# A change to a kernel

A Trainium2 kernel in raw Bass. Each change is traced through the code before it is run; then its result is given, and at the end why.

## The inputs

From the reference program:

~~~python
D_MODEL = 1024
BATCH = 1
SEQ = 2048
DEPTH = 1
DEC_BATCH = 1
DEC_SEQ = 512
PAST_LEN = 128
MIX_WIDTH = D_MODEL
RET_WIDTH = MIX_WIDTH // 2
RET_HEADS = 4
RET_DK = RET_WIDTH // RET_HEADS
RET_DV = RET_WIDTH // RET_HEADS
RET_CHUNK = 128
MLA_HEADS = 8
MLA_D_NOPE = 64
MLA_D_ROPE = 32
MLA_D_V = (MIX_WIDTH - RET_WIDTH) // MLA_HEADS
MLA_Q_LORA = D_MODEL // 4
MLA_KV_LORA = D_MODEL // 8
MLA_BLOCK_Q = 128
N_EXPERTS = 16
EXPERT_FF = D_MODEL
EC_CAPACITY_FACTOR = 2
ROPE_BASE = 10000.0
LN_EPS = 1e-5
RMS_EPS = 1e-6
DN_ALPHA = (2.0 * DEPTH) ** 0.25
DN_BETA = (8.0 * DEPTH) ** -0.25
IN_COLS = 4 * RET_WIDTH + MLA_Q_LORA + MLA_KV_LORA + MLA_D_ROPE
kernel_name = "hymba_retnet_mla_ec_moe_encoder"
_drawn_inputs = setup_inputs
def setup_inputs(seed: int = 0) -> dict:
    key = jax.random.key(seed)
    ks = jax.random.split(key, 24)
    f32 = jnp.float32
    nrm = lambda k, shape, scale: jax.random.normal(k, shape, f32) * scale
    decay_base = jnp.asarray(np.log(2.0 ** (5 + np.arange(RET_HEADS)) - 1.0), f32)
    return {
        "x_prompt": nrm(ks[0], (BATCH, SEQ, D_MODEL), 1.0),
        "x_sample": nrm(ks[1], (DEC_BATCH, DEC_SEQ, D_MODEL), 1.0),
        "w_in": nrm(ks[2], (DEPTH, D_MODEL, IN_COLS), D_MODEL ** -0.5),
        "ret_decay_fwd": decay_base[None] + nrm(ks[3], (DEPTH, RET_HEADS), 0.1),
        "ret_decay_bwd": decay_base[None] + nrm(ks[4], (DEPTH, RET_HEADS), 0.1),
        "ret_gn_w": 1.0 + nrm(ks[5], (DEPTH, RET_WIDTH), 0.01),
        "mla_q_norm_w": 1.0 + nrm(ks[6], (DEPTH, MLA_Q_LORA), 0.01),
        "mla_w_uq": nrm(ks[7], (DEPTH, MLA_Q_LORA, MLA_HEADS * (MLA_D_NOPE + MLA_D_ROPE)), MLA_Q_LORA ** -0.5),
        "mla_kv_norm_w": 1.0 + nrm(ks[8], (DEPTH, MLA_KV_LORA), 0.01),
        "mla_w_ukv": nrm(ks[9], (DEPTH, MLA_KV_LORA, MLA_HEADS * (MLA_D_NOPE + MLA_D_V)), MLA_KV_LORA ** -0.5),
        "mla_out_norm_w": 1.0 + nrm(ks[10], (DEPTH, MLA_HEADS * MLA_D_V), 0.01),
        "w_out": nrm(ks[11], (DEPTH, MIX_WIDTH, D_MODEL), MIX_WIDTH ** -0.5 * DN_BETA),
        "ln1_w": 1.0 + nrm(ks[12], (DEPTH, D_MODEL), 0.01),
        "ln1_b": nrm(ks[13], (DEPTH, D_MODEL), 0.01),
        "w_router": nrm(ks[14], (DEPTH, D_MODEL, N_EXPERTS), D_MODEL ** -0.5),
        "w_gate": nrm(ks[15], (DEPTH, N_EXPERTS, D_MODEL, EXPERT_FF), D_MODEL ** -0.5),
        "w_up": nrm(ks[16], (DEPTH, N_EXPERTS, D_MODEL, EXPERT_FF), D_MODEL ** -0.5),
        "w_down": nrm(ks[17], (DEPTH, N_EXPERTS, EXPERT_FF, D_MODEL), EXPERT_FF ** -0.5 * DN_BETA),
        "ln2_w": 1.0 + nrm(ks[18], (DEPTH, D_MODEL), 0.01),
        "ln2_b": nrm(ks[19], (DEPTH, D_MODEL), 0.01),
    }
def setup_inputs(seed=0):
    import zlib
    import numpy as np
    out = dict(_drawn_inputs(seed))
    spreads = {}
    factors = {'ret_gn_w': 8.0,
     'mla_q_norm_w': 8.0,
     'mla_kv_norm_w': 7.296,
     'mla_out_norm_w': 8.0,
     'ln1_w': 4.835,
     'ln1_b': 5.082,
     'ln2_w': 5.783,
     'ln2_b': 5.681}
    for name, (base, spread) in spreads.items():
        noise = np.random.default_rng([zlib.crc32(name.encode()), seed]).standard_normal(out[name].shape)
        drawn = base * np.exp(spread * noise) if base else spread * noise
        out[name] = __import__('jax').numpy.asarray(drawn.astype(out[name].dtype))
    for name, factor in factors.items():
        out[name] = (out[name] * factor).astype(out[name].dtype)
    return out
~~~

## The kernel

This version passes the check below. Parts that the changes do not touch are left out, as marked.

~~~python
from contextlib import ExitStack
import concourse.bass as bass
from concourse import mybir
F32 = mybir.dt.float32
F32R = mybir.dt.float32r
BF16 = mybir.dt.bfloat16
F16 = mybir.dt.float16
I32 = mybir.dt.int32
ALU = mybir.AluOpType
ACT = mybir.ActivationFunctionType
AX = mybir.AxisListType.X
P = 128
D = 1024
DK = D // P
SEQ_P, SEQ_S = 2048, 512
T = SEQ_P + SEQ_S
NT = T // P
# ... lines 18 to 20 left out
QL, KVL, KR = 256, 128, 32
LAT = QL + KVL + KR
MH, MN, MV = 8, 64, 64
# ... lines 24 to 28 left out
MSCALE = float(MN + KR) ** -0.5
# ... lines 30 to 35 left out
def wait_from_one(eng, sem, n):
    if isinstance(n, int) and n <= 0:
        return
    eng.wait_ge(sem, n)
def wait_apart(eng, sem, n, passed):
    eng.wait_ge(sem, n).then_inc(passed, 1)
# ... lines 42 to 53 left out
class Core:
# ... lines 55 to 58 left out
    def sem(self, name):
        self.counted.append(self.nc.alloc_semaphore(name))
        return self.counted[-1]
# ... lines 62 to 66 left out
    def free_ended(self, still_waited):
        ended = self.ended + [sem for sem in self.lasting if sem not in still_waited]
        self.lasting = [sem for sem in self.lasting if sem in still_waited]
# ... lines 70 to 86 left out
def split_weights(c, ph, name, src, hi, lo, width, n_stage=2):
    stage = [c.shared[:, width * b:width * (b + 1)] for b in range(n_stage)]
    loaded = [c.sem(f"{name}_loaded{b}") for b in range(n_stage)]
    hi_made, lo_made = c.sem(name + "_hi_made"), c.sem(name + "_lo_made")
    rows = src.rearrange("(k p) n -> k p n", p=P)
    def load(sp, first, past):
        for k in range(first, past):
            wait_from_one(sp, lo_made, k - n_stage + 1)
            sp.dma_start(stage[k % n_stage], rows[k]).then_inc(loaded[k % n_stage], 16)
# ... lines 96 to 104 left out
    return load, make_hi, make_lo, hi_made, lo_made
# ... lines 106 to 108 left out
def retention_forward_phase(c):
# ... lines 110 to 112 left out
    with ExitStack() as ph:
# ... lines 114 to 119 left out
        ident_in, const_in, decays_in = (c.sem(n) for n in ("ident_in", "const_in", "decays_in"))
        ln_steps, log_steps, exps, tables = (c.sem(n) for n in ("ln_steps", "log_steps", "exp_steps", "tables"))
# ... lines 122 to 139 left out
        x_in = [c.sem(f"a_x_in{b}") for b in range(2)]
        rt_in = [c.sem(f"a_rt_in{b}") for b in range(2)]
        rec_out = c.rec_out = [c.lasting_sem(f"a_rec_out{b}") for b in range(2)]
        xT_out = [c.sem(f"a_xT_out{b}") for b in range(2)]
        early_in = c.sem("a_early_in")
# ... lines 145 to 147 left out
        s = {n: c.sem("a_" + n) for n in names}
# ... lines 149 to 168 left out
        with nc.Block(no_gpsimd_drain=True) as block:
# ... lines 170 to 211 left out
            def _(pe):
                def turn(t, b, arrived):
                    pe.wait_ge(x_in[b], arrived)
# ... lines 215 to 220 left out
                def project(t, b, g, bank, done, bank_read):
                    if not isinstance(t, int) or t >= 2:
                        pe.wait_ge(bank_read, t)
                    for k in range(DK):
                        cols = slice(g * RW, (g + 1) * RW)
# ... lines 226 to 279 left out
                def project_first():
                    cols = [slice(g * RW, (g + 1) * RW) for g in range(3)]
# ... lines 282 to 459 left out
def retention_backward_phase(c, latents):
# ... lines 461 to 464 left out
    big = c.big = c.w_then_q.enter_context(nc.sbuf_tensor("w_then_q", [P, DK * W], F32R))
# ... lines 466 to 468 left out
    d["kn"] = nc.dram_tensor("kn", (2, MH * MN, T), F32, kind="Internal").ap()
    d["kr"] = nc.dram_tensor("kr", (2, KR, T), F32, kind="Internal").ap()
    d["qn"] = nc.dram_tensor("qn", (2, MH * MN, T), F32, kind="Internal").ap()
    d["qr"] = nc.dram_tensor("qr", (2, MH * KR, T), F32, kind="Internal").ap()
    d["v"] = nc.dram_tensor("v", (2, NT, P, MH * MV), F32, kind="Internal").ap()
    with ExitStack() as ph:
# ... lines 475 to 483 left out
        rt = [sb(f"rope_kr{b}", [P, 2, KR]) for b in range(4)]
# ... lines 485 to 490 left out
        kr_rot, kr_rot2 = sb("kr_rot", [P, KR]), sb("kr_rot2", [P, KR])
# ... lines 492 to 496 left out
        kr = [sb(f"kr_pair{b}", [KR, 2, P], F32R) for b in range(2)]
# ... lines 498 to 510 left out
        pair = [cq_hi[:, :, 2 * D:T], cq_lo[:, :, 2 * D:T], pair2[:]]
# ... lines 512 to 515 left out
        turned1 = krT[:, 2 * D:T]
# ... lines 517 to 524 left out
        x_in = [c.sem(f"b_x_in{b}") for b in range(2)]
        rt_in = [c.sem(f"b_rt_in{b}") for b in range(4)]
        rec_in = [c.sem(f"b_rec_in{b}") for b in range(2)]
        ret_out = [c.lasting_sem(f"b_ret_out{b}") for b in range(2)]
        raw_in = [c.sem(f"b_raw_in{b}") for b in range(6)]
        kr_out = [c.lasting_sem(f"b_kr_out{b}") for b in range(2)]
        cos_sin_in = [c.sem(f"b_cos_sin_in{b}") for b in range(2)]
# ... lines 532 to 538 left out
        s = {n: c.sem("b_" + n) for n in names}
# ... lines 540 to 544 left out
        at_block = lambda u: slice((3 - u % 4) * P, (4 - u % 4) * P)
# ... lines 546 to 554 left out
        def uq_parts(k, dst):
# ... lines 556 to 558 left out
            for g in range(2):
                hh = h + g
                parts.append((src[:, g, :, 0:MN], dst[:, :, hh * MN:(hh + 1) * MN]))
                for a in range(2):
                    at = 512 + 256 * a + KR * hh
                    parts.append((src[:, g, :, MN + KR * a:MN + KR * (a + 1)], dst[:, :, at:at + KR]))
# ... lines 565 to 590 left out
        with nc.Block(no_gpsimd_drain=True) as block:
            @block.sync
            def _(sp):
# ... lines 594 to 614 left out
                def load_cos_sin(i):
# ... lines 616 to 618 left out
                    cols = slice((NB - 1 - i) * 512, (NB - i) * 512)
                    for a in range(2):
                        for g in range(4):
                            sp.dma_start(cos_sin[b][KR * g:KR * (g + 1), a, :], d["rope_qT"][KR * a:KR * (a + 1), cols]
                                         ).then_inc(cos_sin_in[b], 16)
                def store_pair(u, what):
                    i, step = preps(u)
                    tb = NB - 1 - i
                    cols = slice(tb * 512, (tb + 1) * 512)
# ... lines 628 to 630 left out
                    elif what == "R":
                        dst = d["qr"][:, P * (step // 2):P * (step // 2 + 1), cols].rearrange("a p n -> p a n")
                    else:
                        dst = d["kn" if what == "K" else "qn"][:, P * step:P * (step + 1), cols].rearrange(
# ... lines 635 to 683 left out
            def _(g):
# ... lines 685 to 688 left out
                k_hi, q_hi = cq_hi[:, 1, :], big[:, 0:T]
                KQ, first = MN + KR, slice(0, 512)
                g.dma_start(k_hi[0:MN, :].bitcast(F32), d["kn"][0, 0:MN, :]).then_inc(c.head0_in, 16)
                g.dma_start(k_hi[MN:KQ, :].bitcast(F32), d["kr"][0]).then_inc(c.head0_in, 16)
                wait_stored(g, NT + 1, "Q")
                g.dma_start(q_hi[0:MN, first].bitcast(F32), d["qn"][0, 0:MN, first]).then_inc(c.head0_in, 16)
                wait_stored(g, NT + 2, "R")
                g.dma_start(q_hi[MN:KQ, first].bitcast(F32), d["qr"][0, 0:KR, first]).then_inc(c.head0_in, 16)
            @block.tensor
            def _(pe):
# ... lines 699 to 712 left out
                def prepare(u, what):
# ... lines 714 to 723 left out
                    if what == "V":
# ... lines 725 to 727 left out
                        cols = slice(step * P, (step + 1) * P)
                        ins = mm3(pe, out, (ckv_ring[b][0][:, cols], ckv_ring[b][1][:, cols]), wv, True, True)
                    elif what == "K":
                        cols = slice(step * P, (step + 1) * P)
                        ins = mm3(pe, out, (wk[0][:, cols], wk[1][:, cols]), ckv_ring[b], True, True)
                    else:
                        at = step * P if what == "Q" else 512 + (step % 2) * 256 + (step // 2) * P
                        cols = slice(at, at + P)
# ... lines 736 to 749 left out
                for u in range(LAST):
# ... lines 751 to 770 left out
                    if before:
# ... lines 772 to 777 left out
                        pe.transpose(ps[0:KR, 5, 3 * P:4 * P], lat[1 - b][:, 3 * P:LAT], c.ident
# ... lines 779 to 791 left out
            def _(a):
# ... lines 793 to 816 left out
                for u in range(LAST):
# ... lines 818 to 828 left out
                    if before:
# ... lines 830 to 842 left out
                        a.activation(kr[1 - b][:, 0, :], ps[0:KR, 5, 3 * P:4 * P], ACT.Copy
# ... lines 844 to 864 left out
            def _(v):
# ... lines 866 to 893 left out
                for u in range(LAST):
# ... lines 895 to 925 left out
                    if before:
# ... lines 927 to 936 left out
                        v.tensor_tensor(kr[1 - b][:, 1, :], ps[0:KR, 5, 3 * P:4 * P], kr[1 - b][:, 0, :].bitcast(F32),
# ... lines 938 to 940 left out
                    if now:
# ... lines 942 to 955 left out
                        half = KR // 2
# ... lines 957 to 990 left out
                        else:
                            wait_from_one(v, s["rope_summed"], n)
                            v.tensor_tensor(turned2[:], ps[:, prep_bank(item_no[u, what]), :], cos_sin[i % 2][:, 1, :],
                                            ALU.mult).then_inc(s["rope_turned"], 1)
                            v.wait_ge(s["rope_turned"], u - PREP0 + 1)
                            v.tensor_tensor(turned1, turned1, turned2[:], ALU.add).then_inc(s["rope_summed"], 1)
                            m = pair_no[u, what]
                            v.wait_ge(s["pair_hi_made"], m + 1)
                            v.tensor_tensor(pair[home[m]][:, 1, :], turned1, pair[home[m]][:, 0, :].bitcast(F32), ALU.subtract
                                            ).then_inc(s["pair_lo_made"], 1)
NB = T // 512
SLOTS = 4 * 8 + 2
UNITS = 4 * 8 + 2
BLOCK_OF = [j // 8 for j in range(SLOTS)]
PREP_MISC = 2 * NB + 3 + 1
def key_tile(j):
    return 2 * (j % 8) if j < 32 else NTP + 2 * (j - 32)
def head_plan():
    units = [[] for _ in range(SLOTS)]
    misc = [[] for _ in range(SLOTS)]
    def place(start, todo):
        for n, u in enumerate(todo):
            extra = len(todo) - 6
            units[start + (n // 2 if n < 2 * extra else n - extra)].append(u)
    place(0, [(False, 1, r) for r in range(8)])
    place(8, [(False, 2, r) for r in range(8)])
    place(16, [(False, 3, r) for r in range(8)] + [(False, 4, r) for r in range(2)])
    place(24, [(True, 0, r) for r in range(8)])
    for n, j in enumerate((1, 2, 3, 4, 5)):
        misc[j].append(("K", True, n))
    misc[6].append(("row", False, 1))
    misc[9].append(("out", False, 0))
    for n, j in enumerate((10, 11, 12, 13, 15)):
        misc[j].append(("Q", True, n))
    misc[14].append(("row", False, 2))
    misc[17].append(("out", False, 1))
    for n, j in enumerate((18, 19, 20)):
        misc[j].append(("V", True, n))
    misc[22].append(("row", False, 3))
    misc[24].append(("row", False, 4))
    misc[25].append(("out", False, 2))
    misc[30].append(("row", True, 0))
    misc[33].append(("out", False, 3))
    return units, misc
def attention_phase(c, latents):
    nc, d = c.nc, c.d
    ps = c.psum
    c.clear_semaphores()
    KQ = MN + KR
    AHEAD = 14
    LATE = 2
    FIRST = AHEAD - LATE
    FIRST_ROW_AT = 10
    TOTAL = MH * SLOTS
    d["max_row"] = nc.dram_tensor("max_row", (2, 512), F32, kind="Internal").ap()
    starts = [(h * SLOTS + 8 * qb, h, qb) for h in range(MH) for qb in range(NB)]
    with ExitStack() as ph:
        sb = lambda n, s, dt=F32: ph.enter_context(nc.sbuf_tensor(n, s, dt))
        big = c.big
        qT = [(big[:, 0:T], big[:, T:2 * T]), (sb("qT_hi1", [P, T], F32R)[:], sb("qT_lo1", [P, T], F32R)[:])]
        kT = [(latents[0][:, 1 - b, :], latents[1][:, 1 - b, :]) for b in range(2)]
        VW = 2 * MV + 2
        vals = [(sb(f"v_lo_hi{b}", [P, NT, VW], F32R), sb(f"gap_v{b}", [P, 24]))[0] for b in range(2)]
        wide = lambda at: at.rearrange("p (z n) -> p z n", z=2)
        added = [wide(latents[4][:, D * b:D * (b + 1)]) for b in range(2)]
        added_up = [latents[4][:, 2 * D:T], sb("added_up1", [P, 512])[:]]
        ones = sb("ones_col", [P, 64])
        p_hi, p_lo = ([wide(latents[2 + a][:, D * b:D * (b + 1)]) for b in range(2)]
                      + [wide(big[:, 2 * T + a * D:2 * T + (a + 1) * D]), sb(f"p_{n}3", [P, 2, 512], F32R)[:]]
                      for a, n in enumerate(("hi", "lo")))
        pieces = [[sb(f"added_piece{k}{b}", [P, 512], BF16) for k in range(3)] for b in range(2)]
        ones_bf = sb("ones_bf", [P, 2], BF16)
        o_a = [sb(f"o_a{b}", [P, 512]) for b in range(2)]
        o_b = [sb(f"o_b{b}", [MV + 1, 512]) for b in range(2)]
        small = sb("small_part", [P, 4])
        o = [sb(f"o_sb{b}", [P, 4, MV]) for b in range(2)]
        mx, den = sb("mx", [P, 8]), sb("den", [P, 4])
        mx4 = [sb(f"mx4_{b}", [P, 4], F32R) for b in range(2)]
        hi_in = [c.sem(f"m_hi_in{b}") for b in range(2)]
        lo_in = [c.sem(f"m_lo_in{b}") for b in range(2)]
# ... lines 1071 to 1077 stand in the diff
                 "o_taken out_turned half_taken small_taken sums_made den_made half_added o_summed o_made p_added p_added_up "
                 "first_made rest_made second_made third_made ones_set first_row_turned first_row_taken").split()
        s = {n: c.sem("m_" + n) for n in names}
        row_out = [c.sem(f"m_row_out{b}") for b in range(2)]
        row_in = [c.sem(f"m_row_in{b}") for b in range(2)]
        NBH = NB * MH
        def block_no(g):
            return (g // SLOTS) * NB + BLOCK_OF[g % SLOTS]
        row_slot = {min(g0 + (7 if qb < 4 else 1), TOTAL - 1) - AHEAD + 1: n for n, (g0, h, qb) in enumerate(starts)}
        last_of = [g0 + (7 if qb < 4 else 1) for g0, h, qb in starts]
        WHOLE = NBH - 2
        turn_at = [g + (2 if n >= WHOLE else 6 if n % NB < 3 else 7) for n, g in enumerate(last_of)]
        turn_slot = {g: n for n, g in enumerate(turn_at)}
        out_slot = {g + 1: n for n, g in enumerate(turn_at)}
        first_slot = {g + 2: n for n, g in enumerate(last_of) if n < WHOLE}
        second_slot = {g + (4 if n % NB < 3 else 5): n for n, g in enumerate(last_of) if n < WHOLE}
        adds_before, n_adds = [], 0
        for g0, h, qb in starts:
            adds_before.append(n_adds)
            n_adds += 7 if qb < 4 else 1
        def wait_p_free(eng, g):
            if g >= 4:
                n = block_no(g - 4)
                eng.wait_ge(s["mixed"], g - 3)
                eng.wait_ge(s["p_added"], adds_before[n] + max(g - 4 - starts[n][0], 1))
        def unit_bank(n):
            return (5, 0, 2)[n % 3] if n < FIRST else 5
        c.free_ended(c.stores_waited_later + c.o_out)
        with nc.Block(no_gpsimd_drain=True) as block:
            @block.sync
            def _(sp):
                def load(h, i):
                    b, w = h % 2, i // 3 if i < 6 else i - 6
                    rows, rot, heads = slice(MN * h, MN * (h + 1)), slice(KR * h, KR * (h + 1)), slice(MV * h, MV * (h + 1))
                    arrived = (hi_in, lo_in)[w][b]
                    if i in (0, 3):
                        sp.dma_start(kT[b][w][0:MN, :].bitcast(F32), d["kn"][w, rows, :]).then_inc(arrived, 16)
                    elif i in (1, 4):
                        sp.dma_start(qT[b][w][0:MN, :].bitcast(F32), d["qn"][w, rows, :]).then_inc(arrived, 16)
                    elif i in (2, 5):
                        sp.dma_start(qT[b][w][MN:KQ, :].bitcast(F32), d["qr"][w, rot, :]).then_inc(arrived, 16)
                    else:
                        sp.dma_start(vals[b][:, :, MV * (1 - w):MV * (2 - w)].bitcast(F32),
                                     d["v"][w, :, :, heads].rearrange("t p e -> p t e")).then_inc(v_in[b], 16)
                def load_shared(b, w):
                    sp.dma_start(kT[b][w][MN:KQ, :].bitcast(F32), d["kr"][w]).then_inc((hi_in, lo_in)[w][b], 16)
                def turn_row(n):
                    _, h, qb = starts[n]
                    dst = qT[h % 2][0][KQ:KQ + 1, 512 * qb:512 * (qb + 1)].bitcast(F32).rearrange("o (q p) -> o q p", q=4)
                    by_tile = d["max_row"][n % 2].rearrange("(p q) -> q p", q=4).unsqueeze(0)
                    sp.wait_ge(s["mx4_made"], n + 1)
                    sp.dma_start(d["max_row"][n % 2].rearrange("(p q) -> p q", q=4), mx4[n % 2][:].bitcast(F32)
                                 ).then_inc(row_out[n % 2], 16)
                    sp.wait_ge(row_out[n % 2], 16 * ((n + 1) // 2))
                    sp.dma_start(dst, by_tile, allow_slow_non_contiguous=True).then_inc(row_in[n % 2], 16)
                def store_out(n):
                    g0, h, qb = starts[n]
# ... lines 1135 to 1147 stand in the diff
                        if row_slot[g] > 0:
                            turn_row(row_slot[g])
                        else:
# ... lines 1151 to 1156 stand in the diff
                        store_out(out_slot[g])
                    if g in AHEAD_LOADS:
                        k = AHEAD_LOADS[g]
                        sp.dma_start(wo_raw(c, k), d["w_out"][k * P:(k + 1) * P, :]).then_inc(ahead_in, 16)
                    if g == FIRST_CAT:
                        sp.dma_start(feature_weights(c), d["feature_w"]).then_inc(ahead_in, 16)
                        sp.dma_start(first_cat(c)[:, 0:RW], d["ret"][0]).then_inc(ahead_in, 16)
                        for b in range(2):
                            sp.wait_ge(o_out[b], 16 * sum(1 for n in range(NBH) if n % 2 == b and turn_at[n] + 1 <= g))
                        sp.dma_start(first_cat(c)[:, RW:D], d["o"][0].rearrange("p h e -> p (h e)")
                                     ).then_inc(ahead_in, 16)
                    if g >= SLOTS and j == 3 and h < MH - 1:
                        sp.wait_ge(s["scored"], h * SLOTS)
                        sp.wait_ge(s["mixed"], h * SLOTS)
                    if g >= 0 and h < MH - 1 and j % 2 == 1 and 3 <= j < 19:
                        load(h + 1, (j - 3) // 2)
                sp.wait_ge(ahead_in, 16 * (DK + 3))
            def arrivals(h):
                return 64 + (h // 2) * 48
            @block.tensor
            def _(pe):
                def unit(n):
                    h, j = n // SLOTS, n % SLOTS
                    b, qb, r = h % 2, BLOCK_OF[j], j % 8
                    if n == 0:
                        pe.wait_ge(c.head0_in, 64)
                    elif j == 0:
                        pe.wait_ge(hi_in[b], arrivals(h) - (64 if b == 0 else 0))
                    if n == 8:
                        pe.wait_ge(rest_in, 32)
                    wait_from_one(pe, s["unit_reduced"], n if n >= FIRST else n - 2)
                    wait_from_one(pe, s["o_summed"], sum(1 for g in turn_slot if g + AHEAD <= n))
                    for z in range(2):
                        if qb < 4:
                            qt, kb = 4 * qb + r // 2, 2 * (r % 2) + z
                        else:
                            qt, kb = NTP + 2 * r + z, 4
                        ins = pe.matmul(ps[:, unit_bank(n) + z, :], qT[b][0][0:KQ, qt * P:(qt + 1) * P],
                                        kT[b][0][0:KQ, kb * 512:(kb + 1) * 512], start=True, stop=True)
                    ins.then_inc(s["unit_scored"], 1)
                def turn_first_row():
                    pe.wait_ge(s["mx4_made"], 1)
                    for q in range(4):
                        ins = pe.matmul(ps[0:1, 7, q * P:(q + 1) * P], mx4[0][:, q:q + 1].bitcast(F32), c.ident,
                                        start=True, stop=True)
                    ins.then_inc(s["first_row_turned"], 1)
                def score(g, half):
                    h, j = g // SLOTS, g % SLOTS
                    b, qb = h % 2, BLOCK_OF[j]
                    if half == 0:
                        if j % 8 == 0:
                            n = block_no(g)
                            if n == 0:
                                pe.wait_ge(s["first_row_taken"], 1)
                            else:
                                pe.wait_ge(row_in[n % 2], 16 * ((n + 1) // 2))
                        if j == 0:
                            pe.wait_ge(lo_in[b], arrivals(h))
                            if h < 2:
# ... lines 1216 to 1221 stand in the diff
                    ins = mm3(pe, ps[:, 2 * (g % 2) + half, :], (kT[b][0][0:KQ + 1, rows], kT[b][1][0:KQ + 1, rows]),
                              (qT[b][0][0:KQ + 1, q_cols], qT[b][1][0:KQ + 1, q_cols]), True, True)
                    if half == 1:
                        ins.then_inc(s["scored"], 1)
                def mix(g):
                    h, j = g // SLOTS, g % SLOTS
                    b = h % 2
                    first, last = j % 8 == 0, j in (7, 15, 23, 31, 33)
                    if j == 0:
                        pe.wait_ge(v_in[b], 32 * (h // 2 + 1))
                        pe.wait_ge(s["constant_rows"], 1 + 4 * (b + 1))
                    if first:
                        wait_from_one(pe, s["o_taken"], block_no(g))
                    pe.wait_ge(s["lo_made"], g + 1)
                    for z in range(2):
                        pe.matmul(ps[0:MV + 1, 7, :], vals[b][:, key_tile(j) + z, MV:2 * MV + 1], p_lo[g % 4][:, z, :],
                                  start=first and z == 0, stop=last and z == 1)
                    for z in range(2):
                        ins = pe.matmul(ps[:, 4, :], vals[b][:, key_tile(j) + z, 0:2 * MV], p_hi[g % 4][:, z, :],
                                        start=first and z == 0, stop=last and z == 1)
                    ins.then_inc(s["mixed"], 1)
                def turn_out(n, units):
                    pe.wait_ge(s["unit_reduced"], units)
                    pe.wait_ge(s["o_taken"], n + 1)
                    wait_from_one(pe, s["o_summed"], n)
                    for q in range(4):
                        pe.transpose(ps[:, 5, q * P:(q + 1) * P], o_a[n % 2][:, q * P:(q + 1) * P], c.ident)
                    for q in range(4):
                        pe.transpose(ps[:, 6, q * (MV + 1):(q + 1) * (MV + 1)], o_b[n % 2][:, q * P:(q + 1) * P],
                                     c.const[0:MV + 1, C_ID:C_ID + MV + 1])
                    if n < WHOLE:
                        pe.wait_ge(s["third_made"], n + 1)
                        pe.wait_ge(s["ones_set"], 1)
                    else:
                        pe.wait_ge(s["p_added_up"], n + 1)
                    for q in range(4):
                        at = 4 * (MV + 1) + 2 * q
                        if n < WHOLE:
                            for k in range(3):
                                ins = pe.matmul(ps[:, 6, at:at + 1], pieces[n % 2][k][:, q * P:(q + 1) * P], ones_bf[:, 0:1],
                                                start=k == 0, stop=k == 2)
                        else:
                            ins = pe.matmul(ps[:, 6, at:at + 1], added_up[n % 2][:, q * P:(q + 1) * P], ones[:, 0:1],
                                            start=True, stop=True)
                    ins.then_inc(s["out_turned"], 1)
                for g in range(-AHEAD, TOTAL + 3):
                    if 0 <= g + LATE < TOTAL:
                        score(g + LATE, 0)
                    if g in turn_slot:
                        turn_out(turn_slot[g], min(g + AHEAD, TOTAL))
                    if 0 <= g + LATE < TOTAL:
                        score(g + LATE, 1)
                    if g + AHEAD == FIRST_ROW_AT:
                        turn_first_row()
                    if g + AHEAD < TOTAL and g not in turn_slot:
                        unit(g + AHEAD)
                    if 0 <= g < TOTAL:
                        mix(g)
                    if g + AHEAD < TOTAL and g in turn_slot:
                        unit(g + AHEAD)
            @block.scalar
            def _(a):
                def exponentials(g):
                    a.wait_ge(s["scored"], g + 1)
                    src = ps[:, 2 * (g % 2):2 * (g % 2) + 2, :]
                    wait_p_free(a, g)
                    a.activation(p_hi[g % 4], src, ACT.Exp, scale=MSCALE).then_inc(s["hi_made"], 1)
                    a.wait_ge(s["hi_made"], g + 1)
                    a.activation(src, src, ACT.Exp, scale=MSCALE).then_inc(s["raw_made"], 1)
                def take_out(n):
                    a.wait_ge(s["mixed"], last_of[n] + 1)
                    wait_from_one(a, s["out_turned"], n - 1)
                    a.activation(o_b[n % 2][:], ps[0:MV + 1, 7, :], ACT.Copy)
                    a.activation(o_a[n % 2][:], ps[:, 4, :], ACT.Copy).then_inc(s["o_taken"], 1)
                def take_first(n):
                    a.wait_ge(s["p_added_up"], n + 1)
                    wait_from_one(a, s["out_turned"], n - 1)
                    a.activation(pieces[n % 2][0][:], added_up[n % 2][:], ACT.Copy).then_inc(s["first_made"], 1)
                def take_second(n):
                    a.wait_ge(s["rest_made"], n + 1)
# ... lines 1302 to 1309 left out
                a.activation(qT[0][0][KQ:KQ + 1, 0:512], ps[0:1, 7, :], ACT.Copy).then_inc(s["first_row_taken"], 1)
# ... lines 1311 to 1322 left out
            def _(g):
                parts = [(ones[:, 0:2], 1.0)]
                for b in range(2):
                    parts += [(kT[b][0][KQ:KQ + 1, :], -1.0), (kT[b][1][KQ:KQ + 1, :], 0.0), (qT[b][1][KQ:KQ + 1, :], 0.0),
# ... lines 1327 to 1428 left out
def output_phase(c, aff):
    nc, d, ps = c.nc, c.d, c.psum
    with ExitStack() as ph:
# ... lines 1432 to 1459 left out
        cat_in = [c.sem(f"o_cat_in{b}") for b in range(2)]
        x_in = [c.sem(f"o_x_in{b}") for b in range(2)]
# ... lines 1462 to 1468 left out
        s = {n: c.sem("o_" + n) for n in names}
# ... lines 1470 to 1487 left out
        with nc.Block(no_gpsimd_drain=True) as block:
# ... lines 1489 to 1520 left out
            def _(pe):
# ... lines 1522 to 1536 left out
                def project(u, b, half, ks=range(DK)):
                    wait_from_one(pe, s["resid_made"], u - 1)
                    cols = slice(half * 512, (half + 1) * 512)
# ... lines 1540 to 1595 left out
                def project_first():
                    pe.wait_ge(s["lo_a_made"], 1)
                    for k in range(DK):
# ... lines 1599 to 1601 left out
                        for half in range(2):
                            cols = slice(half * 512, (half + 1) * 512)
# ... lines 1604 to 1628 left out
            def _(a):
                def scale(u, b, arrived):
                    wait_from_one(a, cat_in[b], arrived)
# ... lines 1632 to 1718 left out
            def _(v):
# ... lines 1720 to 1744 left out
                def add_last(half, projected, done):
                    b, cols = LAST % 2, slice(512 * half, 512 * (half + 1))
# ... lines 1747 to 1828 left out
                before, after = (slice(0, LAST), slice(LAST, NT))
# ... lines 1830 to 1857 left out
                def weigh_first(half, turned, weighted_done, hi_done, lo_done):
                    ks = slice(4 * half, 4 * half + 4)
# ... lines 1860 to 1880 left out
def moe_phase(c, slot_no, vals):
# ... lines 1882 to 1898 left out
    groups = [(0, slice(0, NTP), slice(0, NTP)), (1, slice(NTP, NT), slice(NTP + 1, NT + 1))]
    with ExitStack() as ph:
# ... lines 1901 to 1966 left out
        x_in = [c.sem(f"f_x_in{b}") for b in range(len(buffers))]
        stored = [c.sem(f"f_stored{b}") for b in range(len(buffers))]
        again_in = [c.sem(f"f_again_in{b}") for b in range(3)]
        xg_in = [c.sem(f"f_xg_in{b}") for b in range(3)]
        raw_in = [c.sem(f"e_raw_in{r}") for r in range(4)]
# ... lines 1972 to 1976 left out
        s = {n: c.sem("e_" + n) for n in names}
# ... lines 1978 to 2002 left out
        with nc.Block(no_gpsimd_drain=True) as block:
# ... lines 2004 to 2076 left out
            def _(g):
# ... lines 2078 to 2135 left out
                for at in (0, 32):
                    rows = slice(at, at + 32)
# ... lines 2138 to 2151 left out
            def _(pe):
# ... lines 2153 to 2209 left out
                def gate_up(e, step):
                    pe.wait_ge(s["lo_made"], e * CHUNKS + (2 * step + 2))
                    for ff in range(2):
# ... lines 2213 to 2217 left out
                        for which, done in ((0, "gate_scored"), (1, "up_scored")):
                            n = 2 * step + which
                            hi, lo = shaped(w_hi[n % 4][:], n), shaped(w_lo[n % 4][:], n)
                            cols = slice(ff * P, (ff + 1) * P)
# ... lines 2222 to 2229 left out
                def down(e, half, more):
# ... lines 2231 to 2233 left out
                    for st, n in ST:
                        for f in range(NF):
# ... lines 2236 to 2239 left out
                            rows = slice(st * P, st * P + n)
                            if st < 2:
                                lo_rows = slice(LO + st * P, LO + st * P + n)
# ... lines 2243 to 2273 left out
            def _(a):
# ... lines 2275 to 2296 left out
                def take_y(e, half, st, n):
# ... lines 2298 to 2305 left out
                    cols = slice(512 * half, 512 * (half + 1))
# ... lines 2307 to 2420 left out
            def _(v):
# ... lines 2422 to 2442 left out
                def take_lists(e):
# ... lines 2444 to 2448 left out
                    for rows, sts in ((slice(0, P), slice(0, 2)), (slice(0, CAP_S), slice(2, 3))):
# ... lines 2450 to 2454 left out
                    for rows, sts in ((slice(0, P), slice(0, 2)), (slice(0, CAP_S), slice(2, 3))):
                        ins = v.tensor_tensor(gate_next[rows, sts], part[rows, sts], listed[rows, sts, 2], ALU.add)
                    ins.then_inc(s["next_made"], 1)
                def keep_lists(e):
# ... lines 2459 to 2461 left out
                    for rows, sts in ((slice(0, P), slice(0, 2)), (slice(0, CAP_S), slice(2, 3))):
# ... lines 2463 to 2472 left out
                def add_halves(e, half):
                    cols = slice(512 * half, 512 * (half + 1))
# ... lines 2475 to 2517 left out
                def add_rows(half, st, n):
                    cols = slice(512 * half, 512 * (half + 1))
# ... lines 2520 to 2592 left out
                def lo_piece(i):
                    n, at = i * PIECE // CH, i * PIECE % CH
                    cols = slice(at, at + PIECE)
# ... lines 2596 to 2705 left out
def build(nc, shapes, phases=99):
# ... lines 2707 to 2709 left out
    d["out"] = nc.dram_tensor("out", (T, D), F32, kind="ExternalOutput").ap()
    d["ret"] = nc.dram_tensor("ret", (NT, P, RW), F32, kind="Internal").ap()
    d["o"] = nc.dram_tensor("o", (NT, P, MH, MV), F32, kind="Internal").ap()
    d["x1"] = nc.dram_tensor("x1", (T, D), F32, kind="Internal").ap()
    d["acc"] = nc.dram_tensor("acc", (T, D), F32, kind="Internal").ap()
    d["rec"] = nc.dram_tensor("rec", (NT, P, 3 * RW), F32, kind="Internal").ap()
    c = Core(nc, d)
    with ExitStack() as ctx:
# ... lines 2718 to 2720 left out
        if phases >= 2:
            c.clear_semaphores()
            kv_side = ctx.enter_context(ExitStack())
            lat = [kv_side.enter_context(nc.sbuf_tensor(n, sh, dt)) for n, sh, dt in (
                ("cq_hi", [P, 2, T], F32R), ("cq_lo", [P, 2, T], F32R), ("ckv_hi", [P, T], F32R),
                ("ckv_lo", [P, T], F32R), ("krT", [P, T], F32))]
# ... lines 2727 to 2742 left out
def constants():
# ... lines 2744 to 2767 left out
    cos, sin = angles(KR)
    rope_kr = np.concatenate([cos, cos, -sin, sin], 1).astype(np.float32)
    rope_qT = np.ascontiguousarray(rope_kr.T)
    return {"consts": c, "rope_tok": rope_tok, "rope_kr": rope_kr, "rope_qT": rope_qT}
def lay_out(x_prompt, x_sample, w_in, ret_decay_fwd, ret_decay_bwd, ret_gn_w, mla_q_norm_w, mla_w_uq,
# ... lines 2773 to 2776 left out
    wq = a(mla_w_uq)[0].reshape(2, P, MH, MN + KR).transpose(2, 1, 0, 3)
    wq = np.concatenate([wq, wq[..., MN + KR // 2:], wq[..., MN:MN + KR // 2]], -1)
    out = {
        "x": np.concatenate([a(x_prompt)[0], a(x_sample)[0]]),
        "w_in": a(w_in)[0], "ret_decay_fwd": a(ret_decay_fwd)[0], "ret_decay_bwd": a(ret_decay_bwd)[0],
        "feature_w": np.concatenate([a(ret_gn_w)[0], a(mla_out_norm_w)[0]]).reshape(DK, P).T,
        "latent_w": np.concatenate([a(mla_q_norm_w)[0], a(mla_kv_norm_w)[0]]).reshape(3, P).T, "w_uq": a(wq),
# ... lines 2784 to 2798 left out
~~~

## The check

Each version is built for the chip and then run in the instruction-level simulator with its race detector on. The run must end, and the outputs must be finite and agree with the reference within bounds. A version can fail by a data race, a semaphore race, a deadlock, NaN or inf, wrong values, a read of memory that it has not written, or a refusal by the build. The simulator fills memory that was never written with NaN and refuses most reads of bytes that still belong to an earlier tile. The race detector takes semaphore waits and drains, with what follows from them, as order. Queue order serves between TensorE's matmuls and transposes, except in the row-tile case below; on another engine it does not order a compute instruction's write after an earlier compute instruction's read, whatever the distance. It also counts as data races, when nothing orders them, two engines on one PSUM bank and 32-partition quadrant, reads included; two matmuls from different row tiles of one tiling mode into one bank and quadrant; and two Pool instructions in which different Q7 cores both read or both write the same 16 partitions, the cores being counted from each operand's start partition. A wait on an engine's compute instruction covers its earlier compute instructions. Most reads of SBUF or PSUM bytes last written under another tensor's name are refused, padding included.

## Change 1, to the kernel above

~~~diff
--- before.py
+++ after.py
@@ -1071,7 +1071,7 @@
         v_in = [c.sem(f"m_v_in{b}") for b in range(2)]
         o_out = c.o_out = [c.lasting_sem(f"m_o_out{b}") for b in range(2)]
         c.o_stores = 16 * (NB * MH) // 2
-        rest_in, ahead_in = c.sem("m_rest_in"), c.sem("m_ahead_in")
+        rest_in, rest_lo_in, ahead_in = c.sem("m_rest_in"), c.sem("m_rest_lo_in"), c.sem("m_ahead_in")
         AHEAD_LOADS = {SLOTS * (n // 2 + 1) + 22 + 2 * (n % 2): n for n in range(DK)}
         FIRST_CAT = SLOTS * (MH - 1) + 20
         names = ("constant_rows scored hi_made raw_made lo_made mixed unit_scored unit_reduced mx4_made "
@@ -1135,13 +1135,13 @@
                     sp.wait_ge(s["o_made"], n + 1)
                     sp.dma_start(d["o"][4 * qb:4 * qb + 4, :, h, :].rearrange("t p e -> p t e"), o[n % 2][:]
                                  ).then_inc(o_out[n % 2], 16)
-                def load_queries(cols, arrived):
-                    sp.dma_start(qT[0][0][0:MN, cols].bitcast(F32), d["qn"][0, 0:MN, cols]).then_inc(arrived, 16)
-                    sp.dma_start(qT[0][0][MN:KQ, cols].bitcast(F32), d["qr"][0, 0:KR, cols]).then_inc(arrived, 16)
-                load_queries(slice(512, T), rest_in)
+                def load_queries(cols, arrived, w):
+                    sp.dma_start(qT[0][w][0:MN, cols].bitcast(F32), d["qn"][w, 0:MN, cols]).then_inc(arrived, 16)
+                    sp.dma_start(qT[0][w][MN:KQ, cols].bitcast(F32), d["qr"][w, 0:KR, cols]).then_inc(arrived, 16)
+                load_queries(slice(512, T), rest_in, 0)
                 load_shared(0, 1)
-                for i in range(3, 6):
-                    load(0, i)
+                load(0, 3)
+                load_queries(slice(0, 512), lo_in[0], 1)
                 for g in range(-AHEAD, TOTAL + 3):
                     h, j = g // SLOTS, g % SLOTS
                     if g in row_slot:
@@ -1151,6 +1151,7 @@
                             c.wait_all_stored(sp)
                             for i in range(6, 8):
                                 load(0, i)
+                            load_queries(slice(512, T), rest_lo_in, 1)
                             for w in range(2):
                                 load_shared(1, w)
                     if g in out_slot:
@@ -1216,6 +1217,8 @@
                                 pe.wait_ge(s["constant_rows"], 1 + 4 * (h + 1))
                             if h == 0:
                                 pe.wait_ge(s["unit_reduced"], FIRST)
+                        if g == 8:
+                            pe.wait_ge(rest_lo_in, 32)
                         wait_from_one(pe, s["lo_made"], g - 1)
                     q_cols = slice(512 * qb, 512 * (qb + 1))
                     rows = slice((key_tile(j) + half) * P, (key_tile(j) + half + 1) * P)
~~~

### Trace

**Step 1: the hunks in order.**
- Hunk 1 adds a semaphore `rest_lo_in` through `c.sem("m_rest_lo_in")`.
- Hunk 2 gives `load_queries` a plane index `w`. At the start of the sync block, `for i in range(3, 6): load(0, i)` becomes `load(0, 3)` plus `load_queries(slice(0, 512), lo_in[0], 1)`. It touches `qT[0][1]`, `kT[0][1]`, `lo_in[0]`, `d["kn"]`, `d["qn"]` and `d["qr"]`.
- Hunk 3 adds `load_queries(slice(512, T), rest_lo_in, 1)` to the branch for row 0, after `c.wait_all_stored(sp)` and `load(0, 6..7)`.
- Hunk 4 adds `if g == 8: pe.wait_ge(rest_lo_in, 32)` in `score`.

**Step 2: do the bytes and shapes still cover everything?**
The old `load(0, 4)` wrote `qT[0][1][0:64, :]` from `d["qn"][1, 0:64, :]`. The old `load(0, 5)` wrote partitions 64 to 95 from `d["qr"][1, 0:32, :]`.

With w = 1, the new function writes `qT[0][1][0:MN, cols]` and `qT[0][1][MN:KQ, cols]` from the same rows. Columns 0:512 and 512:2560 together make all of T = 2560, and no column is written twice. Source and destination are [64, 512] and [32, 512], then [64, 2048] and [32, 2048], viewed as F32 on both sides, so no cast is asked of a sync-issued DMA. The hi call with w = 0 gives its old two transfers. The shapes match.

**Step 3: does `lo_in[0]` still reach its count?**
`arrivals(0)` is 64. Increments before head 0 is scored are `load_shared(0, 1)` 16, `load(0, 3)` 16 (i = 3 gives w = 1, so `lo_in[0]`), and the two query transfers 32. The sum is 64.

The later lo transfers go to `rest_lo_in`, so they cannot fill in for a missing part of the 64. The Trainium skill's page on DMA says that only the full count shows all the data has landed, and warns about transfers sharing one semaphore; here PE waits for the total of all four.

For head 2, `arrivals(2)` is 64 + 48 = 112. `load(2, 3..5)` supplies 48, and those are issued only after `sp.wait_ge(s["scored"], 34)`, behind PE's own wait for 64. Heads 4 and 6 add 48 each as before. The count is unchanged at every even head.

**Step 4: when is the rest of the lo plane issued, and can the sync queue be stuck before it?**
`starts[0]` is (0, 0, 0), so `row_slot` has key min(7, 271) - 13 = -6 for n = 0. The next key is 15 - 13 = 2. The sync loop starts at g = -14; trips -14 to -7 have no row, no `out_slot`, no `AHEAD_LOADS`, and `g >= 0` is false. At g = -6, `row_slot[g] > 0` is false, so the else branch runs: `wait_all_stored`, the two value loads, then the new pair.

That wait stood in the same place before and concerns the previous phase's stores. Its body is left out, but nothing in the new wait feeds it. `turn_row(1)`, the first wait on this phase's compute, comes at g = 2, after the new pair has been issued. So PE's wait at g = 8 has no path back to itself.

**Step 5: does every reader of columns 512 and up come after the wait?**
Readers of `qT[0][1]` are the `mm3` calls in `score`; `unit` reads only `qT[b][0]`, and its `rest_in` wait at n = 8 is untouched.

In `score`, g = 0 to 7 has `BLOCK_OF` 0, so `q_cols` is 0:512, which `lo_in[0]` ≥ 64 covers. At g = 8, qb = 1 and `q_cols` is 512:1024. The new `if g == 8` stands at the indentation of `if j == 0`, inside `if half == 0`, ahead of `q_cols` and the `mm3`. Half 1 of g = 8 follows on the same queue.

PE calls `score(g + LATE, 0)` in increasing order, so g = 9, a middle g = 24 (qb = 3) and g = 32, 33 (qb = 4, columns 2048:2560) all run after it. Both rest transfers give 32, exactly the value waited for. No read meets NaN here.

**Step 6: do the later writes race with anything in the buffer?**
`qT[0][1]` is `big[:, T:2 * T]`. `p_hi` and `p_lo` use `big` from 2T on, and hi uses 0:T. Pool's `(qT[b][1][KQ:KQ+1, :], 0.0)` fills partition 96, while the new transfers end at partition 95. `turn_row` writes row 96 of the hi plane only. While g = 0 to 7 reads columns 0:512, the late transfer writes columns 512 and up: disjoint bytes.

Head 2 overwrites the plane at g = 34 + j, with j at least 11 for i = 4. Before it, at j = 3, sync waits for `scored` ≥ 34. PE's 34th score came after `rest_lo_in` ≥ 32, so the earlier write and all head 0 reads are ordered before the overwrite.

**Step 7: are the DRAM sources ready?**
The DRAM pair for columns 512 and up is now read after `wait_all_stored`, later than in the old code, so it loses no ordering. The 0:512 pair holds the position in the sync queue that the whole-width transfer held; that transfer included these same bytes, after the same waits. The preceding sync waits are left out, so their text cannot be checked, but the ordering of these source bytes is not reduced.

**Step 8: the new semaphore.**
`rest_lo_in` is defined before the sync and tensor closures. It is counted like `rest_in`, receives 32 once, and is waited for at 32 once. No further increment can race with that wait or a later clear. How many semaphores are taken is not printed; one more is a small residual risk.

**Step 9: weighing.**
No fault turned up. The riskiest new access is the `mm3` of g = 8 reading `qT[0][1]` columns 512:1024, closed by `pe.wait_ge(rest_lo_in, 32)` directly ahead of it. Overwriting by head 2 is closed by `sp.wait_ge(s["scored"], h * SLOTS)`. The forecast is that the version passes, with the unprinted semaphore budget and `wait_all_stored` as the small remaining doubt.

Verdict before the run: it passes the check (chance of passing: 95 in 100).

### Result

The version passed the check. It also gave the right result on a Trainium2 chip.

## Why change 1 passed

A near version failed with a semaphore race:

~~~text
SemaphoreRace: PE (I-6076) waits for semaphore $218 m_rest_in >= 32, which can be met by SP (I-5709) (incremented it to 16), SP (I-5710) (incremented it to 32) and also by SP (I-5729) (incremented it to 48), SP (I-5730) (incremented it to 64): on hardware the wait may pass after either.
~~~

From that version to this one:

~~~diff
--- before.py
+++ after.py
@@ -1072,5 +1072,5 @@
         o_out = c.o_out = [c.lasting_sem(f"m_o_out{b}") for b in range(2)]
         c.o_stores = 16 * (NB * MH) // 2
-        rest_in, ahead_in = c.sem("m_rest_in"), c.sem("m_ahead_in")
+        rest_in, rest_lo_in, ahead_in = c.sem("m_rest_in"), c.sem("m_rest_lo_in"), c.sem("m_ahead_in")
         AHEAD_LOADS = {SLOTS * (n // 2 + 1) + 22 + 2 * (n % 2): n for n in range(DK)}
         FIRST_CAT = SLOTS * (MH - 1) + 20
@@ -1152,5 +1152,5 @@
                             for i in range(6, 8):
                                 load(0, i)
-                            load_queries(slice(512, T), rest_in, 1)
+                            load_queries(slice(512, T), rest_lo_in, 1)
                             for w in range(2):
                                 load_shared(1, w)
@@ -1219,5 +1219,5 @@
                                 pe.wait_ge(s["unit_reduced"], FIRST)
                         if g == 8:
-                            pe.wait_ge(rest_in, 64)
+                            pe.wait_ge(rest_lo_in, 32)
                         wait_from_one(pe, s["lo_made"], g - 1)
                     q_cols = slice(512 * qb, 512 * (qb + 1))
~~~

The risky access is the `mm3` of g = 8, which reads `qT[0][1]` columns 512:1024 after the lo plane was split in two. `pe.wait_ge(rest_lo_in, 32)` stands ahead of it on PE, and `load_queries(slice(512, T), rest_lo_in, 1)` gives that semaphore exactly two increments of 16.

The separate semaphore is what the near version lacked. There the late lo pair also counted on `rest_in`, and PE waited for 64 at g = 8. The earlier wait, `pe.wait_ge(rest_in, 32)` before unit 8, is meant for the hi pair (16, then 32). The message lists SP's two further increments, to 48 and 64, as able to meet that same wait: nothing holds the lo pair back until PE has passed it, or until the hi pair's increments have arrived. The deciding rule comes from the message, and the Trainium skill's page on DMA agrees: with two DMAs in flight on one semaphore, a later one's early engine completions can fill the count before the earlier has landed. Unit 8, whose query tile is qt = 4, could then read hi columns 512:640 too soon; that harm on a chip is likely but not run.

With `rest_lo_in`, each wait's full count is the sum of only its own two transfers.

The trace in hindsight. The forecast was right. Steps 5 and 8 decided it: the wait at g = 8 precedes every reader of columns 512 and up, and `rest_lo_in` gets 2 × 16 = 32 for one wait at 32. Step 3 recounts correctly: 16 + 16 + 32 = 64 on `lo_in[0]`, then 48 more for head 2, 112. Step 4's key of -6 is 7 - 14 + 1.

Step 8 compares the semaphore to `rest_in` but does not say why reusing `rest_in` would fail; the near version's run shows it. Steps 4 and 7 rested on the unprinted body of `wait_all_stored` and the unprinted earlier sync waits, and step 8 left the semaphore budget open. The pass settles all three for the simulator, and the chip run gave the right result.

To carry over. When a load is split and its later part is issued without waiting for the consumer of an earlier load or for that load's completion, check that its completions do not count on a semaphore whose lower value that consumer still waits for; give it its own semaphore with a full-count wait before the first reader.
